# A change to a kernel

A Trainium2 kernel in raw Bass. Each change is traced through the code before it is run; then its result is given, and at the end why.

## The inputs

From the reference program:

~~~python
D_MODEL = 1024
BATCH = 1
SEQ = 1024
DEPTH = 1
N_BRANCHES = 4
BRANCH_WIDTH = D_MODEL // 4
RMS_EPS = 1e-6
CONV_WIDTH = 4
GLA_HEADS = 4
GLA_DV = BRANCH_WIDTH // GLA_HEADS
GLA_DK = GLA_DV // 2
GLA_RANK = 16
GLA_GATE_NORM = 16.0
GLA_CHUNK = 64
GLA_QK_W = GLA_HEADS * GLA_DK
GLA_V_W = GLA_HEADS * GLA_DV
LRU_WIDTH = BRANCH_WIDTH
LRU_BLOCKS = 4
LRU_C = 8.0
DIFF_HEADS = 4
DIFF_DV = BRANCH_WIDTH // DIFF_HEADS
DIFF_DH = DIFF_DV // 2
DIFF_QK_W = DIFF_HEADS * 2 * DIFF_DH
DIFF_V_W = DIFF_HEADS * DIFF_DV
Q_BLOCK = 128
GDN_HEADS = 4
GDN_DK = BRANCH_WIDTH // GDN_HEADS
GDN_DV = BRANCH_WIDTH // GDN_HEADS
GDN_CHUNK = 64
GDN_QK_W = GDN_HEADS * GDN_DK
GDN_V_W = GDN_HEADS * GDN_DV
IN_SPLITS = (GLA_QK_W, GLA_QK_W, GLA_V_W, GLA_V_W, 2 * GLA_RANK,
             LRU_WIDTH, LRU_WIDTH,
             DIFF_QK_W, DIFF_QK_W, DIFF_V_W,
             2 * GDN_QK_W + GDN_V_W, GDN_V_W, 4 * GDN_HEADS)
D_IN = sum(IN_SPLITS)
MEM_LEN = 256
XATTN_HEADS = 4
TOP_K = 2
~~~

The reference program's inputs, by name, type and shape:

~~~text
x: float32 [1, 1024, 1024]
mem: float32 [1, 256, 1024]
mix_norm: float32 [1, 1024]
w_in: float32 [1, 1024, 3120]
gla_lr_up: float32 [1, 2, 16, 128]
gla_lr_bias: float32 [1, 2, 128]
gla_norm: float32 [1, 64]
lru_conv_w: float32 [1, 4, 256]
lru_conv_b: float32 [1, 256]
lru_w_a: float32 [1, 2, 4, 64, 64]
lru_b_a: float32 [1, 2, 256]
lru_w_x: float32 [1, 2, 4, 64, 64]
lru_b_x: float32 [1, 2, 256]
lru_lambda: float32 [1, 2, 256]
diff_lq1: float32 [1, 32]
diff_lk1: float32 [1, 32]
diff_lq2: float32 [1, 32]
diff_lk2: float32 [1, 32]
diff_norm: float32 [1, 64]
gdn_conv_w: float32 [1, 4, 768]
gdn_a_log: float32 [1, 2, 4]
gdn_dt_bias: float32 [1, 2, 4]
gdn_norm: float32 [1, 64]
merge_w: float32 [1, 4, 1024, 1024]
merge_b: float32 [1, 4, 1024]
branch_up: float32 [1, 4, 256, 1024]
mix_out: float32 [1, 1024, 1024]
xattn_norm: float32 [1, 1024]
mem_norm: float32 [1, 1024]
xattn_wq: float32 [1, 1024, 1024]
xattn_wkv: float32 [1, 1024, 2048]
xattn_wo: float32 [1, 1024, 1024]
moe_norm: float32 [1, 1024]
moe_w_group: float32 [1, 1024, 4]
moe_b_group: float32 [1, 4]
moe_w_expert: float32 [1, 1024, 32]
moe_b_expert: float32 [1, 32]
moe_w1: float32 [1, 32, 1024, 512]
moe_w3: float32 [1, 32, 1024, 512]
moe_w2: float32 [1, 32, 512, 1024]
final_norm: float32 [1024]
~~~

## The kernel

This version passes the check below. Parts that the changes do not touch are left out, as marked.

~~~python
import math
from contextlib import ExitStack
import concourse.bass as bass
from concourse import mybir
P = 128
T = 1024
D = 1024
KT = D // P
TT = T // P
NH = 4
WS = 256.0
GSCALE = 1 / 16
NLAND = 4
EARLY = (2, 3, 4, 5)
LATE = (0, 3)
PSCALE = 16.0
NE = 32
NG = 4
GE = NE // NG
DE = D // 2
KE = DE // P
NOV = (2 * T - 1) // P
NBLK = NE + NOV
BATCHES = ((0, 3), (3, 6), (6, 8))
# ... lines 25 to 27 left out
U32 = mybir.dt.uint32
ALU = mybir.AluOpType
ACT = mybir.ActivationFunctionType
AX = mybir.AxisListType
EPS = 1e-6
LN_EXP = "natural_log_exp_and_others"
SILU = "silu_and_others"
GQ, GK, GV, GOG, GLR = 0, 128, 256, 512, 768
LX, LG = 800, 1056
DQ, DK, DV = 1312, 1568, 1824
NQKV, NZ, NBA = 2080, 2848, 3104
C_MERGEB = 0
C_LRB = 32
C_LCW = 34
C_LCB = 42
C_LBA = 44
C_LBX = 48
C_LAM = 52
C_GCW = 56
C_MGAIN = 80
NCOLS = 88
R_GLAN, R_DIFFN, R_GDNN = 0, 64, 128
R_ALOG, R_DTB = 192, 200
R_DL = 208
R_BG, R_BE = 336, 340
NROWS = 372
class Counter:
    def __init__(self, sem, name, known):
        self.sem, self.name, self.n, self.known, self.found = sem, name, 0, known, {}
    def mark(self, *key):
        self.n += 1
        assert key not in self.found, (self.name, key)
        self.found[key] = self.n
        return self.sem, 1
    def at(self, *key):
        if self.known is None:
            return self.sem, 1
        return self.sem, self.known[self.name][key]
    def last(self):
        return self.sem, self.n
def plan_panels(A):
    panels = []
    def kview(w):
        return w.rearrange("(k p) n -> p k n", p=P)
    def add(name, parts, groups):
        nk = max(k0 + s.shape[1] for s, k0, c0 in parts)
        panels.append(dict(name=name, parts=parts, nk=nk, groups=groups))
    w_in = kview(A["w_in"])
    def fm(name, c, n=2):
        return [(name, jt, half) for jt in range(n) for half in range(2)]
    def tm(name):
        return [(name, tp) for tp in range(TT // 2)]
    def proj(name, col, groups):
        add(name, [(w_in[:, :, col:col + 256], 0, 0)], groups)
    def merge(i):
        mw = kview(A["merge_w"][i])
        up = kview(A["branch_up"][i])
        for q in range(4) if i != 3 else LATE:
            pairs = [[(kind, i, 2 * q + jt, half) for half in range(2)] for jt in range(2) for kind in ("gate", "up")]
            if (i, q) != (3, 0):
                pairs = [[pairs[2 * jt][half], pairs[2 * jt + 1][half]] for jt in range(2) for half in range(2)]
            add(f"merge{i}{q}", [(mw[:, :, q * 256:q * 256 + 256], 0, 0), (up[:, :, q * 256:q * 256 + 256], KT, 0)],
                [kind for pair in pairs for kind in pair])
            if (i, q) == (3, 0):
                add("late3", [(up[:, :, 128 * j:128 * j + 256], j - EARLY[0], 0) for j in EARLY[::2]],
                    [("up", 3, j, half) for j in EARLY for half in range(2)])
    def early(*qs):
        for q in qs:
            add(f"early{q}", [(kview(A["merge_w"][3])[:, :, q * 256:q * 256 + 256], 0, 0)],
                [("gate", 3, 2 * q + jt, half) for jt in range(2) for half in range(2)])
# ... lines 98 to 130 left out
    at = [0]
    index = {p["name"]: i for i, p in enumerate(panels)}
    def parts_of(kind):
        return 1 if kind[0] == "up" else 4
# ... lines 135 to 169 left out
    for tt in range(TT // 2):
# ... lines 171 to 227 left out
    for tt in range(TT):
        late += [("norm_tile", "x1", tt)] + [None] * 3
    late += [None] * (64 + 32 + 18 - late.count(None))
    last = 2 * NH - 1
# ... lines 232 to 244 left out
def build(nc, A, out, known):
# ... lines 246 to 256 left out
    with ExitStack() as ctx:
        def sem(name):
            return ctx.enter_context(nc.semaphore(name))
        def counter(name):
            if name not in counters:
                counters[name] = Counter(sem(name), name, known)
            return counters[name]
        SB = ctx.enter_context(nc.sbuf_tensor("arena", [P, 52992], F32))
        PS = ctx.enter_context(nc.psum_tensor("psum", [P, 8, 512], F32))
        def f32(off, *shape):
            n = 1
            for s in shape:
                n *= s
            v = SB[:, off:off + n]
            if len(shape) == 2:
                v = v.rearrange("p (a b) -> p a b", b=shape[1])
            if len(shape) == 3:
                v = v.rearrange("p (a b c) -> p a b c", b=shape[1], c=shape[2])
            return v
        def f16(off, *shape):
            n = 1
            for s in shape:
                n *= s
            v = SB[:, off:off + n // 2].bitcast(F16)
            if len(shape) == 2:
                v = v.rearrange("p (a b) -> p a b", b=shape[1])
            if len(shape) == 3:
                v = v.rearrange("p (a b c) -> p a b c", b=shape[1], c=shape[2])
            return v
        at = [0]
        def take(n):
            at[0] += n
            return at[0] - n
# ... lines 290 to 296 left out
        H = (f16(take(4096), KT, T), f16(take(4096), KT, T))
        H_OFF = at[0] - 8192
        MG_OFF = take(8192)
        merged = f32(MG_OFF, KT, T)
        YP_OFF = take(4096)
        Y = [(f16(YP_OFF + 2048 * s, 2, T), f16(YP_OFF + 2048 * s + 1024, 2, T)) for s in range(2)]
        LAND = [f32(take(512), 2, 256) for _ in range(NLAND)]
        W = [(f16(take(1280), 10, 256), f16(take(1280), 10, 256)) for _ in range(2)]
        SG_OFF = take(2048)
        SG = [f32(SG_OFF + 512 * s, 512) for s in range(4)]
        gain_row = f32(SG_OFF, D)
        BR = take(0)
        BR_N = 52992 - BR
        X = f32(BR + 8192, TT, D)
        MP = (f16(BR, KT, T), f16(BR + 4096, KT, T))
        XH = [f32(BR + 16384 + 1024 * s, D) for s in range(2)]
        SQ = f32(BR + 18432, D)
        XSQ = f32(BR + 4104, D)
        sc0 = small
        def scol(n):
            nonlocal sc0
            sc0 += n
            assert sc0 <= 3840
            return f32(sc0 - n, n)
# ... lines 321 to 328 left out
        MEMT = (f16(MG_OFF, KT, 256), f16(MG_OFF + 1024, KT, 256))
        MEM = f32(YP_OFF, 2, D)
        XK = (f16(MG_OFF + 4096, KT, 256), f16(MG_OFF + 5120, KT, 256))
        XV = (f16(MG_OFF + 6144, 2, D), f16(MG_OFF + 7168, 2, D))
        H2 = H
        XQ = MP
        XO = XQ
        XP = [f32(YP_OFF + 1024 * s, 4, 256) for s in range(2)]
        XPT = [(f16(YP_OFF + 2048 + 1024 * s, 2, 512), f16(YP_OFF + 2560 + 1024 * s, 2, 512)) for s in range(2)]
        o = BR
        LXP = SB[:, o:o + 2056].rearrange("p (a b) -> p a b", b=1028)
        LU = f32(o + 2056, 2, T)
        LG_ = f32(o + 4104, 2, T)
        LHS = f32(o + 6152, 2, T)
        LR_, LI_, LA_, LTH, LM, LXI, LH1 = (f32(o + 8200 + 1024 * j, T) for j in range(7))
        LW = f32(MG_OFF, 8, P)
        GQK = f32(BR, 2, T)
        TA, TB, TC = (f32(BR + 2048 + 1024 * j, T) for j in range(3))
        GS = f32(BR + 2048, 64)
        GUP = f32(BR + 2048 + 64, 64)
        GST = [f32(BR + 5120 + 512 * s, 512) for s in range(2)]
        GBOTH = f32(BR + 8192, TT, 512)
        GO = f32(BR + 6144, TT, 256)
        GOGT = f32(BR + 8192, TT, 256)
        GTMP = f32(BR + 8192 + 2048, TT, 256)
        QT_ = f32(BR + 12288, T)
        KTM = f32(BR + 13312, TT, P)
        GSM = f32(BR + 14336, TT, 256)
        GLRT = f32(BR + 16384, T)
        GVT = f32(BR + 17408, TT, 256)
        LRUP = scol(256)
        g_em, g_ee, g_eem, g_mid, g_end = (scol(TT) for _ in range(5))
        DQT = (f16(BR, 2, T), f16(BR + 1024, 2, T))
        DKT = (f16(BR + 2048, 2, T), f16(BR + 3072, 2, T))
        DVT = (f16(BR + 4096, TT, 256), f16(BR + 5120, TT, 256))
        DO = f32(BR + 6144, TT, 256)
        DWH = f32(BR + 10112, 1920)
        DS = [f32(BR + 12032 + 2048 * s, 2, T) for s in range(2)]
        DAT = [(f16(BR + 16128 + 1024 * s, TT, P), f16(BR + 16640 + 1024 * s, TT, P)) for s in range(2)]
        QSTACK = (f16(BR + 8192, 2, T), f16(BR + 18176, 2, T))
        KSTACK = (f16(YP_OFF, 2, T), f16(YP_OFF + 1024, 2, T))
        DTMP = f32(BR + 16128, TT, 256)
# ... lines 371 to 375 left out
        NQ = f32(BR, 2, T)
        NK = f32(BR + 2048, 2, T)
        NKT = f32(BR + 4096, TT, 256)
        NVT = f32(BR + 6144, TT, 256)
        NO = f32(BR + 8192, TT, 256)
        NS = [f32(BR + 10240 + 256 * d, 2, P) for d in range(2)]
        OFF = ((slice(64, P), slice(0, 64)), (slice(0, 64), slice(64, P)))
        UN = BR + 11776
        LQ_OFF = (UN, YP_OFF + 2048)
        LQ = [f32(o, 2048) for o in LQ_OFF]
        NLT = [[f32(o + 1024 * d, NH, P) for d in range(2)] for o in LQ_OFF]
        NQT = [[f32(o + 1024 * d + 512, NH, P) for d in range(2)] for o in LQ_OFF]
        NX, NY, NZ_ = ([f32(UN + 2048 + 1536 * d + 512 * j, NH, P) for d in range(2)] for j in range(3))
        NKE, NKD, NWK, NQD, NVN = ([f32(UN + 5120 + 1280 * d + 256 * j, 2, P) for d in range(2)] for j in range(5))
        GDIAG = [f32(UN + 5120 + 1024 * b, 32, 32) for b in range(2)]
        XZC = [f32(BR + 10752 + 512 * s, 16, 32) for s in range(2)]
        INV_OFF = (BR + 8192, BR + 2048)
        NU = [f32(o, 32, 32) for o in INV_OFF]
        NUT = [f32(o + 1024, 32, 32) for o in INV_OFF]
        RAW = [SB[:, o:o + 2056].rearrange("p (a b) -> p a b", b=1028) for o in (UN, BR + 8184)]
        RAW_OF = {"nq": RAW[0], "nk": RAW[1], "nv": RAW[0]}
        NVF = f32(UN + 2056, 2, T)
        NSQ = f32(UN + 4104, 2, T)
        NZT = f32(UN, TT, 256)
        NTMP = f32(UN + 2048, TT, 256)
        assert UN + 7680 <= 52992, UN
        NBA_ = scol(128)
# ... lines 403 to 409 left out
        SLOT_OF = (0, 2, 1, 3)
        n_las, n_bes = n_t[2], n_t[3]
        LAS = n_las.rearrange("p (d c h) -> p d c h", d=2, c=TT)
        BES = n_bes.rearrange("p (d c h) -> p d c h", d=2, c=TT)
        BETA = n_beta.rearrange("p (d c h) -> p d c h", d=2, c=TT)
        LAd = n_la.rearrange("p (d c h) -> p d c h", d=2, c=TT)
        EG = n_eg.rearrange("p (k d c h) -> p k d c h", k=3, d=2, c=TT)
        CD = n_cd.rearrange("p (d c t) -> p d c t", d=2, c=TT)
        FIN = {
# ... lines 419 to 426 left out
        YSLOT = {1: 0, 0: 1, 2: 0, 3: 1}
        XLAND = [f32(H_OFF, KT, DE), f32(H_OFF + 4096, KT, DE), f32(H_OFF + 8192, KE, D)]
        XW = [tuple(f16(H_OFF + 12288 + 4096 * m + 2048 * s, *((KT, DE) if m < 2 else (KE, D))) for s in range(2)) for m in range(3)]
        XW_LAST = tuple(f16(H_OFF + 12288 + 2048 * s, KE, D) for s in range(2))
        XR = [f32(H_OFF + 24576 + 1024 * s, D) for s in range(2)]
        GU = f32(H_OFF + 26624, DE)
        GUT = tuple(f16(H_OFF + 27136 + 256 * s, KE, P) for s in range(2))
        assert H_OFF + 27648 <= SG_OFF
        o = SG_OFF + 1024
        WR = f32(o, KT, 36)
        K_INT = f32(o + 288, 88).bitcast(I32)
        K_F = f32(o + 376, 88)
        K_DESC, K_E, K_J, K_TOK = K_F[:, 0:32], K_F[:, 32:64], K_F[:, 64:80], K_F[:, 80:88]
        GATE = f32(o + 464, 2, TT)
        SLOT = f32(o + 480, 2, TT)
        SLOTU = f32(o + 496, 2 * TT).bitcast(U32)
        IDX = f32(o + 512, NBLK).bitcast(U32)
        OVI = f32(o + 561, 17).bitcast(I32)
        f_ss, f_r = f32(o + 580, TT), f32(o + 588, TT)
        K2_INT = f32(o + 600, NBLK + 1 + P).bitcast(I32)
        K2_F = f32(o + 776, NBLK + 1 + P)
        K_BLK, K_ROW = K2_F[:, 0:NBLK + 1], K2_F[:, NBLK + 1:NBLK + 1 + P]
        XT2 = [tuple(f16(BR + 16384 + 1024 * s + 512 * q, KT, P) for q in range(2)) for s in range(2)]
        XN = [f32(H_OFF + 16384 + 1024 * tt, D) for tt in range(TT)]
        WRP = tuple(scol(18 * KT).bitcast(F16).rearrange("p (k n) -> p k n", k=KT) for q in range(2))
        ST16, ONES16 = (scol(P // 2).bitcast(F16) for _ in range(2))
        XT = [tuple(f16(BR + 1024 * s + 512 * q, KT, P) for q in range(2)) for s in range(2)]
        YB = [f32(BR + 2048 + 1024 * s, 2, 512) for s in range(2)]
        SL = f32(BR + 4096, DE)
# ... lines 456 to 458 left out
        OH = f16(o + 1056, 2, TT, NE)
        r_pr = f32(o + 1312, 2 * TT, NE)
        t_tok = f16(o + 1824, 2, TT, NE)
        T_ROW = f16(o + 2080, 2 * TT, P)
        o += 3104
        r_lg, r_g4, r_w4, r_cnt, r_nov, r_inc, r_sb = (f32(o + 32 * j, NE) for j in range(7))
        r_gm, r_gs, r_m1, r_m2, r_x, r_ex, r_wm = (f32(o + 224 + 8 * j, TT) for j in range(7))
# ... lines 466 to 472 left out
        YG = [f32(H_OFF + 8192 * k, TT, D) for k in range(2)]
        XH_OUT = [YG[0][:, tt, :] for tt in range(TT)]
        WSRC = tuple(A[n].rearrange("e (p k) n -> p e k n", p=P) for n in ("w1", "w3", "w2"))
        XH_D, YROWS = A["xhat"], A["yrows"]
        def row_of(which, tt):
            return XH[tt % 2]
        def bc(ap, *shape):
            return ap.broadcast_to(list(shape))
        def heads(ap):
            return bc(ap.unsqueeze(2), P, NH, 64)
        def over(ap, n=NH):
            return bc(ap.unsqueeze(1), P, n, P)
# ... lines 485 to 487 left out
            def wt(c0, c1, k0=0):
                return [lambda k, q=q: w[q][:, k0 + k, c0:c1] for q in range(2)]
            def act(pair, c0, c1):
                return [lambda k, q=q: pair[q][:, k, c0:c1] for q in range(2)]
# ... lines 492 to 517 left out
        N_STACK = 16
# ... lines 519 to 523 left out
        def lo_of(c):
            return (pool_lo if c in pool_chunks else vec_lo).at(c)
        def emptied(g):
            kind = kind_of[g]
            if kind[0] in ("up", "mix", "wo", "wk", "wv", "wq", "dq", "dk", "dv"):
                return counter("vec_evac").at(g)
            return counter("act_evac").at(g)
        late = [n for n, k in enumerate(kind_of) if k[:2] == ("up", 3) and k[2] in EARLY]
        def bank_of(n):
            return PS[:, 2 + late.index(n) % 6 if n in late else n % 2, :]
        def bank_user(n):
            if n in late:
                return late[late.index(n) - 6] if late.index(n) >= 6 else -1
            return max([m for m in range(n) if m not in late and (n - m) % 2 == 0], default=-1)
# ... lines 538 to 543 left out
        def added(n):
            return counter("pool_merge" if kind_of[n][1] == 0 else "vec_merge").at(n)
        def gate_of(n):
            return g_of[("gate",) + kind_of[n][1:]]
        def up_of(n):
            return g_of[("up",) + kind_of[n][1:]]
        early = [n for n in gates if kind_of[n][1] == 3 and kind_of[n][2] in EARLY]
        def early_gate(kind):
            return f32(BR + 4096 * kind[3] + 512 * kind[2], 512)
# ... lines 553 to 555 left out
        N_PAR = 4
# ... lines 557 to 560 left out
        GAINS = ["x", "mem", "x1", "x2"]
# ... lines 562 to 568 left out
        LAST_MM = len(kind_of) - 1
        w_in = [[sem(f"w{n}_in{half}") for half in range(2)] for n in (1, 3, 2)]
        w_hi = [sem(f"w{n}_hi") for n in (1, 3, 2)]
        w_lo = [sem(f"w{n}_lo") for n in (1, 3, 2)]
        rows_in = [sem(f"rows_in{s}") for s in range(2)]
        y_out = [sem(f"y_out{s}") for s in range(2)]
        pe_xt, pe_a1, pe_a3, pe_gt, pe_y = (sem(f"expert_pe_{n}") for n in ("xt", "a1", "a3", "gt", "y"))
        pe_used = (pe_a1, pe_a3, pe_y)
        act_sl, act_xt, act_gt, act_y = (sem(f"expert_act_{n}") for n in ("silu", "xt", "gt", "y"))
        vec_g, vec_xt, vec_gt = (sem(f"expert_vec_{n}") for n in ("g", "xt", "gt"))
        y_in = [sem(f"y_in{tt}") for tt in range(TT)]
        out_done = sem("out_done")
        spare_rows = sem("spare_rows")
        def after(eng, semaphore, value):
            if not (isinstance(value, int) and value <= 0):
                eng.wait_ge(semaphore, value)
        def experts(eng, prologue, period, epilogue):
            prologue()
            period(0, 0, 0)
            period(1, 1, 0)
            with eng.Fori(1, NE // 2 - 1) as n:
                period(2 * n, 0, n)
                period(2 * n + 1, 1, n)
            period(NE - 2, 0, NE // 2 - 1)
            period(NE - 1, 1, NE // 2 - 1)
            epilogue()
        def known_to_be(e, last):
            return isinstance(e, int) and e == last
        def pieces(e, m):
            return XW_LAST if m == 2 and known_to_be(e, NE - 1) else XW[m]
        def half_of(w, half):
            n = w.shape[1] // 2
            return w[:, half * n:half * n + n, :]
        def make_hi(e, m, half):
            act = nc.scalar
            act.wait_ge(w_in[m][half], 16 * e + 16)
            if m == 2 and known_to_be(e, NE - 1):
                act.wait_ge(pe_a1, NE)
            elif half == 0:
                after(act, pe_used[m], (1, 1, 2)[m] * e)
            nc.scalar.activation(half_of(pieces(e, m)[0], half), half_of(XLAND[m], half), ACT.Copy, scale=WS).then_inc(w_hi[m], 1)
        def make_lo(e, m, half):
            nc.vector.wait_ge(w_hi[m], 2 * e + half + 1)
            hi, lo = pieces(e, m)
            nc.vector.scalar_tensor_tensor(half_of(lo, half), half_of(XLAND[m], half), WS, half_of(hi, half),
                                           ALU.mult, ALU.subtract).then_inc(w_lo[m], 1)
        def beyond(eng, body):
            number = eng.value_load(OVI[0:1, 16:17], min_val=0, max_val=NOV)
            with eng.Fori(0, NOV) as j:
                with eng.If(number > j):
                    body(j + NE, j)
            return number
        @block.tensor
        def _(pe):
            for step in schedule:
# ... lines 624 to 755 left out
                elif what == "diff_qk":
# ... lines 757 to 763 left out
                    for m in range(2):
                        if u:
                            pe.wait_ge(*v.at("max", u - 1, m))
                        for half in range(2):
                            mm = nc.tensor.matmul(PS[:, 2 + 2 * m + half, :], QSTACK[h % 2][:, m, qt * P:qt * P + P],
# ... lines 769 to 1026 left out
            def table_beyond():
                pe.wait_ge(*v.at("table_beyond"))
                for j in range(2 * TT):
                    mm = nc.tensor.matmul(PS[:, 7, 300:300 + NOV], T_ROW[:, j, :], t_blk[:, j, :], start=j == 0, stop=j == 2 * TT - 1)
                mm.then_inc(*q.mark("table_beyond"))
                down(NE - 1)
            def x_tr(e, s, n):
                pe.wait_ge(rows_in[s], 16 * n + 16)
                after(pe, act_xt, 2 * e)
                after(pe, vec_xt, 2 * e)
                xs = XR[s].rearrange("p (q k) -> p k q", k=KT)
                for k in range(KT):
                    tr = nc.tensor.transpose(PS[:, k // 4, (k % 4) * P:(k % 4) * P + P], xs[:, k, :], ident)
                    if k % 4 == 3:
                        tr.then_inc(pe_xt, 1)
            def product(bank, left, right, m, e, columns, done):
                n = right[0].shape[1]
                for k in range(n):
                    if k % (n // 2) == 0:
                        pe.wait_ge(w_lo[m], 2 * e + 1 + 2 * k // n)
                    for a, b in ((0, 0), (0, 1), (1, 0)):
                        mm = nc.tensor.matmul(PS[:, bank, :], left[a][:, k, :], right[b][:, k, columns],
                                              start=k + a + b == 0, stop=(k == n - 1 and a == 1))
                mm.then_inc(done, 1)
            def up(e, s, n):
                pe.wait_ge(act_xt, 2 * e + 2)
                pe.wait_ge(vec_xt, 2 * e + 2)
                after(pe, vec_g, e)
                product(2, XT[s], XW[0], 0, e, slice(0, DE), pe_a1)
                product(3, XT[s], XW[1], 1, e, slice(0, DE), pe_a3)
            def g_tr(e):
                pe.wait_ge(vec_g, e + 1)
                after(pe, vec_gt, e)
                gs = GU.rearrange("p (q k) -> p k q", k=KE)
                for k in range(KE):
                    tr = nc.tensor.transpose(PS[:, 4, k * P:k * P + P], gs[:, k, :], ident)
                tr.then_inc(pe_gt, 1)
            def down(e):
                pe.wait_ge(vec_gt, e + 1)
                after(pe, act_y, 2 * e)
                for half in range(2):
                    product(5 + half, GUT, pieces(e, 2), 2, e, slice(half * 512, half * 512 + 512), pe_y)
            def period(e, s, n):
                up(e, s, n)
                if not known_to_be(e, NE - 1):
                    x_tr(e + 1, 1 - s, n + s)
                if not known_to_be(e, 0):
                    down(e - 1)
                g_tr(e)
            def block_beyond(e, j):
                x_tr(e, 0, j + NE // 2)
                up(e, 0, j + NE // 2)
                g_tr(e)
                down(e)
# ... lines 1081 to 1084 left out
        def _(sp):
# ... lines 1086 to 1150 left out
            def load(e, m, done):
                for half in range(2):
                    sp.wait_ge(w_lo[m], 2 * done - 1 + half)
                    sp.dma_start(half_of(XLAND[m], half).unsqueeze(1), WSRC[m][:, bass.ds(e, 1), half * (KT, KT, KE)[m] // 2:(half + 1) * (KT, KT, KE)[m] // 2])\
                        .then_inc(w_in[m][half], 16)
            def ahead(e, s, n):
                for m in range(2):
                    if not (isinstance(e, int) and e >= NE - 2):
                        load(e + 2, m, e + 2)
                if not (known_to_be(e, 0) or known_to_be(e, NE - 1)):
                    load(e + 1, 2, e + 1)
            def load_beyond(e, j):
                expert = sp.value_load(OVI[0:1, bass.ds(j, 1)], min_val=0, max_val=NE - 1)
                for m in range(3):
                    load(expert, m, e)
            experts(sp, lambda: [load(1, m, 1) for m in range(3)], ahead, lambda: None)
            sp.wait_ge(*counter("vec_route").at("gates"))
            beyond(sp, load_beyond)
            for tt in range(TT):
                sp.wait_ge(*counter("vec_final").at("out", tt))
                sp.dma_start(out[tt * P:tt * P + P, :], XH_OUT[tt]).then_inc(out_done, 16)
            sp.wait_ge(out_done, 16 * TT)
        landed, n_land = {}, [0] * NLAND
        for i, p in enumerate(panels):
            for k in range(0, p["nk"], 2):
                c = chunk0[i] + k // 2
                n_land[c % NLAND] += 16 * sum(k0 <= k < k0 + s.shape[1] for s, k0, c0 in p["parts"])
                landed[c] = n_land[c % NLAND]
        @block.scalar
        def _(act):
            S = nc.scalar
            for step in schedule:
# ... lines 1183 to 1192 left out
                elif what == "evac":
# ... lines 1194 to 1201 left out
                    if name == "gate":
                        slot = gate_no[n] % 2
                        if gate_no[n] >= 2 and gates[gate_no[n] - 2] in early:
                            act.wait_ge(gate_out[slot], 16 * sum(m < n and gate_no[m] % 2 == slot for m in early))
                        elif gate_no[n] >= 2:
                            act.wait_ge(*counter("vec_evac").at(up_of(gates[gate_no[n] - 2])))
# ... lines 1208 to 1462 left out
                elif what == "diff_exp":
# ... lines 1464 to 1467 left out
                    for m in range(2):
                        act.wait_ge(*v.at("max", u, m))
                        S.activation(DS[u % 2][:, m, :], DS[u % 2][:, m, :], ACT.Exp, scale=-1.0,
                                     bias=d_mx[u % 2][:, m:m + 1], accum_out=d_l[u % 2][:, m:m + 1])\
# ... lines 1472 to 1660 left out
            act.wait_ge(*v.at("top_diff"))
            S.activation(r_ex, r_x, ACT.Exp).then_inc(*a.mark("top_exp"))
            S.preload_act_table_set(SILU)
            for m in (1, 2):
# ... lines 1665 to 1668 left out
            def silu(e):
                act.wait_ge(pe_a1, e + 1)
                after(act, vec_g, e)
                S.activation(SL, PS[:, 2, :], ACT.Silu, scale=1 / WS).then_inc(act_sl, 1)
            def x_copy(e, s):
                for half in range(2):
                    act.wait_ge(pe_xt, 2 * e + 1 + half)
                    S.activation(XT[s][0][:, 4 * half:4 * half + 4, :], PS[:, half, :].rearrange("p (k n) -> p k n", k=4),
                                 ACT.Copy).then_inc(act_xt, 1)
            def y_copy(e, s, n):
                after(act, y_out[s], 16 * n)
                for half in range(2):
                    act.wait_ge(pe_y, 2 * e + 1 + half)
                    S.activation(YB[s][:, half, :], PS[:, 5 + half, :], ACT.Copy, scale=1 / (WS * GSCALE)).then_inc(act_y, 1)
                act.wait_ge(act_y, 2 * e + 2)
                S.dma_start(YROWS[bass.ds(e * P, P), :], YB[s].rearrange("p a b -> p (a b)")).then_inc(y_out[s], 16)
            def g_copy(e):
                act.wait_ge(pe_gt, e + 1)
                S.activation(GUT[0], PS[:, 4, :].rearrange("p (k n) -> p k n", k=KE), ACT.Copy).then_inc(act_gt, 1)
# ... lines 1688 to 1706 left out
            def block_beyond(e, j):
                for m in range(3):
                    make_hi(e, m, 0)
                    make_hi(e, m, 1)
                x_copy(e, 0)
                silu(e)
                g_copy(e)
                y_copy(e, 0, j + NE // 2)
# ... lines 1715 to 1719 left out
            for t0, t1 in BATCHES:
                for tt in range(t0, t1):
                    act.wait_ge(*v.at("sum", tt))
                    S.activation(YG[1][:, tt, :], X[:, tt, :], ACT.Square, accum_out=f_ss[:, tt:tt + 1]).then_inc(*a.mark("sq", tt))
                act.wait_ge(*a.last())
                S.activation(f_r[:, t0:t1], f_ss[:, t0:t1], ACT.Ln, scale=1 / D, bias=eps_col).then_inc(*a.mark("ln", t0))
# ... lines 1726 to 1728 left out
        def _(dve):
            V = nc.vector
            def log1p(x, z, q, s, c, key, half=1.0):
                dve.wait_ge(*c.last())
                V.tensor_scalar(z, x, 2.0, None, ALU.add).then_inc(*c.mark(key, "d"))
                dve.wait_ge(*c.last())
                V.reciprocal(z, z).then_inc(*c.mark(key, "r"))
                dve.wait_ge(*c.last())
                V.tensor_tensor(z, z, x, ALU.mult).then_inc(*c.mark(key, "z"))
# ... lines 1738 to 1749 left out
            for step in schedule:
# ... lines 1751 to 1891 left out
                elif what == "lru_pre":
# ... lines 1893 to 1896 left out
                    dve.wait_ge(*v.last())
                    V.tensor_tensor(l_t, lam, l_q, ALU.min).then_inc(*v.mark("nabs"))
                    dve.wait_ge(*counter("act_lru").at("e"))
                    log1p(l_e, l_z, l_q, l_s, v, "log1p")
                    V.tensor_scalar(l_q, lam, -1.0, 0.0, ALU.mult, ALU.max).then_inc(*v.mark("relu"))
                    dve.wait_ge(*v.last())
                    V.tensor_tensor(l_s, l_s, l_q, ALU.add).then_inc(*v.mark("sp"))
# ... lines 1904 to 1949 left out
                elif what == "gla_scan":
# ... lines 1951 to 1953 left out
                    dve.wait_ge(*v.at("z", d))
                    V.scalar_tensor_tensor(TA, TA, 0.0, TB, ALU.max, ALU.add).then_inc(*v.mark("sp", d))
                    dve.wait_ge(*v.last())
                    for c in range(TT):
# ... lines 1958 to 1979 left out
                elif what == "gla_s":
# ... lines 1981 to 2002 left out
                    V.scalar_tensor_tensor(st.rearrange("p (h n) -> p h n", h=NH), PS[:, 2:6, 0:P], 3e38,
                                           over(inc_b if d else inc_f), ALU.min, ALU.mult).then_inc(*v.mark("st", d, i))
                elif what == "gla_o":
                    d, i = step[1:]
# ... lines 2007 to 2056 left out
                elif what == "diff_qk":
# ... lines 2058 to 2060 left out
                    if qt == 0:
                        dve.wait_ge(*a.at("w"))
                        if u:
                            dve.wait_ge(*v.at("max", u - 1, 1))
                        slope = 2.0 ** (-8.0 / NH)
                        V.tensor_scalar(DWH, DWH, slope if h else -slope * 32 ** 0.5, None, ALU.mult).then_inc(*v.mark("wh", h))
                        dve.wait_ge(*v.last())
                    for m in range(2):
# ... lines 2069 to 2072 left out
                        V.tensor_tensor_reduce(out=DS[u % 2][:, m, :], in0=PS[:, 2 + 2 * m:4 + 2 * m, :].rearrange("p a b -> p (a b)"),
                                               in1=DWH[:, 896 - P * qt:896 - P * qt + T], scale=-32 ** -0.5, scalar=3e38,
                                               op0=ALU.add, op1=ALU.min, accum_out=d_mx[u % 2][:, m:m + 1])\
                            .then_inc(*v.mark("max", u, m))
                elif what == "diff_comb":
                    u = step[1]
                    v, a, q = counter("vec_diff"), counter("act_diff"), counter("pe_diff")
                    dve.wait_ge(*a.at("p", u, 1))
                    if u >= 2:
                        dve.wait_ge(*a.at("o", u - 2))
                    V.reciprocal(d_rl[u % 2], d_l[u % 2]).then_inc(*v.mark("rl", u))
                    dve.wait_ge(*v.last())
                    V.scalar_tensor_tensor(d_c[u % 2], d_l[u % 2][:, 0:1], d_rl[u % 2][:, 1:2], d_lam[:, 3:4], ALU.mult, ALU.mult)\
# ... lines 2086 to 2121 left out
                elif what == "gdn_scal":
# ... lines 2123 to 2132 left out
                    dve.wait_ge(*v.last())
                    V.tensor_tensor(n_t[1], n_t[0], n_t[2], ALU.min).then_inc(*v.mark("nabs"))
                    dve.wait_ge(*a.at("e"))
                    log1p(n_t[1], n_t[2], n_t[3], n_la, v, "log1p")
                    V.scalar_tensor_tensor(n_t[0], n_t[0], 0.0, n_la, ALU.max, ALU.add).then_inc(*v.mark("sp"))
                    dve.wait_ge(*v.last())
                    dve.wait_ge(*a.at("al"))
# ... lines 2140 to 2142 left out
                elif what == "gdn_gam":
                    v, a = counter("vec_gdnp"), counter("act_gdnp")
                    dve.wait_ge(*a.at("eg"))
                    for by_slot, by_head in ((n_las, n_la), (n_bes, n_beta)):
                        for u in range(2):
                            V.tensor_copy(by_slot.rearrange("p (a u t) -> p a u t", u=2, t=2)[:, :, u, :],
                                          by_head.rearrange("p (a t u) -> p a t u", t=2, u=2)[:, :, :, u])\
                                .then_inc(*v.mark("slots", by_slot is n_bes, u))
                    for par in range(2):
                        hp = slice(64 * par, 64 * par + 64)
# ... lines 2153 to 2155 left out
                elif what == "gdn_a":
# ... lines 2157 to 2159 left out
                    for d in range(2):
                        c = i if d == 0 else TT - 1 - i
                        B1, B2 = (PS[:, 3 + 3 * d + b, :].rearrange("p (h n) -> p h n", h=NH) for b in range(2))
                        if part == 1:
# ... lines 2164 to 2169 left out
                            BB = PS[:, 3 + 3 * d:5 + 3 * d, :]
# ... lines 2171 to 2175 left out
                elif what == "gdn_inv":
                    b, first_row, next_row = step[1:]
                    v = counter("vec_gdn")
                    U, UT = NU[b], NUT[b]
# ... lines 2180 to 2247 left out
                elif what == "xattn_n":
                    g = step[1]
                    v, a, q = (counter(f"{e}_xattn") for e in ("vec", "act", "pe"))
                    for j in range(2):
                        dve.wait_ge(*a.at("p", g, 2 * j + 1))
                        V.reciprocal(x_l[g % 2][:, 2 * j:2 * j + 2], x_l[g % 2][:, 2 * j:2 * j + 2]).then_inc(*v.mark("rl", g, j))
                        dve.wait_ge(*v.last())
                        V.tensor_tensor(XP[g % 2][:, 2 * j:2 * j + 2, :], XP[g % 2][:, 2 * j:2 * j + 2, :],
# ... lines 2256 to 2275 left out
            NEG = 1e30
            def then(instruction, *key):
                instruction.then_inc(*v.mark(*key))
                dve.wait_ge(*v.last())
            def first(dst, diff, w, n, key):
                then(V.scalar_tensor_tensor(w, diff, 0.0, bc(K_DESC[:, 32 - n:32].unsqueeze(1), P, TT, n), ALU.is_ge, ALU.mult), *key, "weighted")
                then(V.tensor_reduce(r_wm, w, AX.X, ALU.max), *key, "first")
                then(V.tensor_tensor(dst, w, bc(r_wm.unsqueeze(2), P, TT, n), ALU.is_equal), *key, "one")
# ... lines 2284 to 2323 left out
            def slots_and_gates():
# ... lines 2325 to 2334 left out
                then(V.tensor_tensor(r_pos, pos, r_mk, ALU.add), "rank_shifted")
                then(V.scalar_tensor_tensor(r_pos, bc(K_E.unsqueeze(1), P, TT, NE), float(P), r_pos, ALU.mult, ALU.add), "slots")
                then(V.tensor_tensor(by_choice, chosen, bc(r_pos.rearrange("p t e -> p (t e)").unsqueeze(1), P, 2, TT * NE), ALU.mult), "slot_of")
                slots = SLOT.rearrange("p k t -> p (k t)")
                then(V.tensor_reduce(slots, r_pr, AX.X, ALU.add), "slot")
                then(V.tensor_tensor(t_ge, bc(slots.unsqueeze(2), P, 2 * TT, NOV + 1), bc(K_BLK[:, NE:].unsqueeze(1), P, 2 * TT, NOV + 1), ALU.is_ge),
                     "slot_ge")
                then(V.tensor_reduce(t_sum, t_ge[:, :, 0:NOV], AX.X, ALU.add), "slot_block")
                then(V.scalar_tensor_tensor(t_row, t_sum, -float(P), slots, ALU.mult, ALU.add), "slot_row")
                then(V.tensor_scalar(t_row, t_row, -float(P * (NE - 1)), None, ALU.add), "slot_row0")
                dve.wait_ge(*a.at("top_exp"))
                then(V.tensor_copy(SLOTU, slots), "slots_int")
                then(V.tensor_reduce(r_gs, e4, AX.X, ALU.add), "group_sum")
                then(V.tensor_scalar(r_gm, r_ex, 1.0, None, ALU.add), "pair_sum")
                then(V.tensor_tensor(r_gs, r_gs, r_gm, ALU.mult), "sums")
                then(V.reciprocal(GATE[:, 0, :], r_gs), "gate0")
                then(V.tensor_tensor(GATE[:, 1, :], GATE[:, 0, :], r_ex, ALU.mult), "gate1")
                then(V.tensor_tensor(r_cmp, bc(K_J.unsqueeze(2), P, 16, NE), bc(r_inc.unsqueeze(1), P, 16, NE), ALU.is_ge), "ends")
                then(V.tensor_reduce(r_ov[:, 0:16], r_cmp, AX.X, ALU.add), "owners")
                then(V.tensor_copy(r_ov[:, 16:17], r_inc[:, NE - 1:NE]), "number")
                then(V.tensor_copy(OVI, r_ov), "owners_int")
            def rows_beyond():
                then(V.tensor_tensor(T_ROW, bc(K_ROW.unsqueeze(1), P, 2 * TT, P), bc(t_row.unsqueeze(2), P, 2 * TT, P), ALU.is_equal),
                     "slot_row_one")
                then(V.tensor_tensor(t_blk, t_ge[:, :, 0:NOV], t_ge[:, :, 1:NOV + 1], ALU.subtract), "slot_block_one")
                for k in range(2):
                    blk = t_blk[:, k * TT:k * TT + TT, :]
                    then(V.tensor_tensor(blk, blk, bc(K_TOK.unsqueeze(2), P, TT, NOV), ALU.mult), "table_beyond" if k else "table_beyond0")
            def index_beyond():
                dve.wait_ge(*q.at("table_beyond"))
                then(V.tensor_copy(IDX[:, NE:NBLK], PS[:, 7, 300:300 + NOV]), "gates")
            def g_mul(e):
                dve.wait_ge(act_sl, e + 1)
                dve.wait_ge(pe_a3, e + 1)
                after(dve, pe_gt, e)
                V.scalar_tensor_tensor(GU, PS[:, 3, :], GSCALE / WS, SL, ALU.mult, ALU.mult).then_inc(vec_g, 1)
            def x_copy(e, s):
                for half in range(2):
                    dve.wait_ge(act_xt, 2 * e + 1 + half)
                    ks = slice(4 * half, 4 * half + 4)
                    V.tensor_tensor(XT[s][1][:, ks, :], PS[:, half, :].rearrange("p (k n) -> p k n", k=4), XT[s][0][:, ks, :],
                                    ALU.subtract).then_inc(vec_xt, 1)
            def g_copy(e):
                dve.wait_ge(act_gt, e + 1)
                V.tensor_tensor(GUT[1], PS[:, 4, :].rearrange("p (k n) -> p k n", k=KE), GUT[0], ALU.subtract).then_inc(vec_gt, 1)
# ... lines 2380 to 2398 left out
            def first_rows():
                x_copy(0, 0)
                slots_and_gates()
            def block_beyond(e, j):
                for m in range(3):
                    make_lo(e, m, 0)
                    make_lo(e, m, 1)
                x_copy(e, 0)
                g_mul(e)
                g_copy(e)
            experts(dve, first_rows, period, index_beyond)
            beyond(dve, block_beyond)
            v, a = counter("vec_final"), counter("act_final")
            def sums(t0, t1):
                for tt in range(t0, t1):
                    dve.wait_ge(y_in[tt], 32)
                    for k in range(2):
                        V.scalar_tensor_tensor(X[:, tt, :], YG[k][:, tt, :], GATE[:, k, tt:tt + 1], X[:, tt, :], ALU.mult, ALU.add)\
                            .then_inc(*v.mark(*(("sum", tt) if k else ("sum0", tt))))
                        if k == 0:
                            dve.wait_ge(*v.last())
            def results(t0, t1):
                dve.wait_ge(*a.at("r", t0))
                for tt in range(t0, t1):
                    V.scalar_tensor_tensor(XH_OUT[tt], X[:, tt, :], f_r[:, tt:tt + 1], gain_row, ALU.mult, ALU.mult)\
                        .then_inc(*v.mark("out", tt))
            dve.wait_ge(gain_in, 16 * (len(GAINS) + 1))
            sums(*BATCHES[0])
            for b in range(1, len(BATCHES)):
                sums(*BATCHES[b])
                results(*BATCHES[b - 1])
            results(*BATCHES[-1])
        @block.gpsimd
        def _(pool):
            G = nc.gpsimd
            c = counter("pool_const")
            def select(dst, src, pattern, base, ch, op, fill, key):
                G.affine_select(out=dst, in_=src, compare_op=op, fill=fill, base=base, pattern=pattern, channel_multiplier=ch)\
                    .then_inc(*c.mark(*key))
# ... lines 2438 to 2441 left out
            ZERO_ROW = f32(YP_OFF, D)
# ... lines 2443 to 2466 left out
            for d in range(2):
                for lv in (5,):
                    B = 2 ** lv
# ... lines 2470 to 2476 left out
            for step in schedule:
# ... lines 2478 to 2520 left out
                elif what == "mm" and kind_of[gid[step[1], step[2]]] == ("nq", 0, 0) and step[3] == 0:
                    po = counter("pool_gdnp")
                    pool.wait_ge(*counter("pe_diff").at("tr", NH * TT - 1, 1))
                    pool.wait_ge(*counter("vec_diff").at("max", NH * TT - 1, 1))
                    G.memset(RAW[0][:, :, 0:2], 0.0).then_inc(*po.mark("pad0"))
                    G.memset(RAW[0][:, :, 2 + T:4 + T], 0.0).then_inc(*po.mark("pad"))
# ... lines 2527 to 2552 left out
                    def spread(dst, of, d):
                        src = XZC[s][:, 8 * of + 4 * d:8 * of + 4 * d + 4, :]
                        return G.tensor_tensor(dst.rearrange("p h (b c) -> p h b c", b=4), bc(src.unsqueeze(2), P, NH, 4, 32),
                                               bc(blk_of.unsqueeze(1).unsqueeze(3), P, NH, 4, 32), ALU.mult)
# ... lines 2557 to 2590 left out
            pool.wait_ge(*v.at("index"))
            for e in range(NE):
                after(pool, pe_xt, 2 * (e - 1))
                G.indirect_dma_start(XR[e % 2], None, XH_D, bass.IndirectOffsetOnAxis(IDX[:, e:e + 1], 0)).then_inc(rows_in[e % 2], 16)
            pool.wait_ge(*v.at("gates"))
            number = pool.value_load(OVI[0:1, 16:17], min_val=0, max_val=NOV)
            pool.wait_ge(y_out[1], 16 * NE // 2)
            pool.wait_ge(y_out[0], 16 * NE // 2)
            with pool.If(number > 0):
                for j in range(NOV):
                    with pool.If(number > j):
                        G.indirect_dma_start(XR[0], None, XH_D, bass.IndirectOffsetOnAxis(IDX[:, NE + j:NE + j + 1], 0)).then_inc(rows_in[0], 16)
                        pool.wait_ge(y_out[0], 16 * NE // 2 + 16 * (j + 1))
            for tt in range(TT):
                for k in range(2):
                    G.indirect_dma_start(YG[k][:, tt, :], None, YROWS, bass.IndirectOffsetOnAxis(SLOTU[:, k * TT + tt:k * TT + tt + 1], 0))\
                        .then_inc(y_in[tt], 16)
    return {n: k.found for n, k in counters.items()}
def pack_small(inputs, np):
    cols = np.zeros((P, NCOLS), np.float32)
    cols[:, C_MGAIN:C_MGAIN + KT] = inputs["moe_norm"][0].reshape(KT, P).T
    cols[:, C_MERGEB:C_MERGEB + 32] = inputs["merge_b"][0].reshape(4 * KT, P).T
    cols[:, C_LRB:C_LRB + 2] = inputs["gla_lr_bias"][0].T
    cols[:, C_LCW:C_LCW + 8] = inputs["lru_conv_w"][0].reshape(4, 2, P).transpose(2, 1, 0).reshape(P, 8)
    cols[:, C_LCB:C_LCB + 2] = inputs["lru_conv_b"][0].reshape(2, P).T
    cols[:, C_LBA:C_LBA + 4] = inputs["lru_b_a"][0].reshape(4, P).T
    cols[:, C_LBX:C_LBX + 4] = inputs["lru_b_x"][0].reshape(4, P).T
    cols[:, C_LAM:C_LAM + 4] = inputs["lru_lambda"][0].reshape(4, P).T
    cols[:, C_GCW:C_GCW + 24] = inputs["gdn_conv_w"][0].reshape(4, 6, P).transpose(2, 1, 0).reshape(P, 24)
    rows = np.concatenate([
        inputs["gla_norm"][0], inputs["diff_norm"][0], inputs["gdn_norm"][0], inputs["gdn_a_log"][0].ravel(),
        inputs["gdn_dt_bias"][0].ravel(), inputs["diff_lq1"][0], inputs["diff_lk1"][0], inputs["diff_lq2"][0],
        inputs["diff_lk2"][0], inputs["moe_b_group"][0], inputs["moe_b_expert"][0]])
    lru_w = np.zeros((P, 8, P), np.float32)
    for d in range(2):
        for gate, name in enumerate(("lru_w_a", "lru_w_x")):
            for b in range(4):
                s = slice(64 * (b % 2), 64 * (b % 2) + 64)
                lru_w[s, 4 * d + 2 * gate + b // 2, s] = inputs[name][0, d, b]
    lr_up = np.zeros((32, 256), np.float32)
    for d in range(2):
        lr_up[16 * d:16 * d + 16, P * d:P * d + P] = inputs["gla_lr_up"][0, d]
    router_w = np.concatenate([inputs["moe_w_group"][0], inputs["moe_w_expert"][0]], axis=1)
    gains = np.stack([inputs["mix_norm"][0], inputs["mem_norm"][0], inputs["xattn_norm"][0], inputs["moe_norm"][0], inputs["final_norm"]])
    return {"cols": cols, "rows": rows, "lru_w": lru_w, "lr_up": lr_up, "gains": gains, "router_w": router_w}
def kernel(**inputs):
# ... lines 2637 to 2646 left out
    def program(known):
        nc = _bacc.Bacc("TRN2", target_bir_lowering=False, num_devices=1)
        A = {n[3:-5]: nc.dram_tensor(n, v.shape, mybir.dt.from_np(v.dtype), kind="ExternalInput").ap()
             for n, v in arrays.items()}
        out = nc.dram_tensor("out_0_dram", (1, T, D), F32, kind="ExternalOutput").ap()
        A["gdn_lq"] = nc.dram_tensor("gdn_lq", (TT, P, 2048), F32, kind="Internal").ap()
        A["early_gates"] = nc.dram_tensor("early_gates", (2 * len(EARLY), P, 512), F32, kind="Internal").ap()
        A["gdn_diag"] = nc.dram_tensor("gdn_diag", (2, 32, 4096), F32, kind="Internal").ap()
        A["gdn_inv"] = nc.dram_tensor("gdn_inv", (2, 2, 32, 4096), F32, kind="Internal").ap()
        A["xhat"] = nc.dram_tensor("xhat", (T, D), F32, kind="Internal").ap()
        A["yrows"] = nc.dram_tensor("yrows", (NBLK * P, D), F32, kind="Internal").ap()
        return nc, build(nc, A, out[0], known)
# ... lines 2659 to 2662 left out
~~~

## The check

Each version is built for the chip and then run in the instruction-level simulator with its race detector on. The run must end, and the outputs must be finite and agree with the reference within bounds. A version can fail by a data race, a semaphore race, a deadlock, NaN or inf, wrong values, a read of memory that it has not written, or a refusal by the build. The simulator fills memory that was never written with NaN and refuses most reads of bytes that still belong to an earlier tile.

## Change 1, to the kernel above

~~~diff
--- before.py
+++ after.py
@@ -443,6 +443,8 @@
         IDX = f32(o + 512, NBLK).bitcast(U32)
         OVI = f32(o + 561, 17).bitcast(I32)
         f_ss, f_r = f32(o + 580, TT), f32(o + 588, TT)
+        SLOT_SORTED, swapped = f32(o + 580, 2, TT), SLOT[:, 1, :]
+        SLOT_EARLY = f32(o + 580, TT).bitcast(U32)
         K2_INT = f32(o + 600, NBLK + 1 + P).bitcast(I32)
         K2_F = f32(o + 776, NBLK + 1 + P)
         K_BLK, K_ROW = K2_F[:, 0:NBLK + 1], K2_F[:, NBLK + 1:NBLK + 1 + P]
@@ -579,6 +581,7 @@
         y_in = [sem(f"y_in{tt}") for tt in range(TT)]
         out_done = sem("out_done")
         spare_rows = sem("spare_rows")
+        low_again = sem("low_rows_again")
         def after(eng, semaphore, value):
             if not (isinstance(value, int) and value <= 0):
                 eng.wait_ge(semaphore, value)
@@ -1165,6 +1168,8 @@
                     load(expert, m, e)
             experts(sp, lambda: [load(1, m, 1) for m in range(3)], ahead, lambda: None)
             sp.wait_ge(*counter("vec_route").at("gates"))
+            for tt in range(TT):
+                sp.wait_ge(y_in[tt], 16)
             beyond(sp, load_beyond)
             for tt in range(TT):
                 sp.wait_ge(*counter("vec_final").at("out", tt))
@@ -2343,12 +2348,24 @@
                 then(V.scalar_tensor_tensor(t_row, t_sum, -float(P), slots, ALU.mult, ALU.add), "slot_row")
                 then(V.tensor_scalar(t_row, t_row, -float(P * (NE - 1)), None, ALU.add), "slot_row0")
                 dve.wait_ge(*a.at("top_exp"))
-                then(V.tensor_copy(SLOTU, slots), "slots_int")
+                then(V.tensor_tensor(SLOT_SORTED[:, 0, :], SLOT[:, 0, :], SLOT[:, 1, :], ALU.min), "slot_low")
+                then(V.tensor_tensor(SLOT_SORTED[:, 1, :], SLOT[:, 0, :], SLOT[:, 1, :], ALU.max), "slot_high")
+                then(V.tensor_copy(SLOTU, SLOT_SORTED.rearrange("p k t -> p (k t)")), "slots_int")
+                then(V.tensor_tensor(swapped, SLOT[:, 0, :], SLOT[:, 1, :], ALU.is_gt), "swapped")
+                then(V.tensor_scalar(SLOT[:, 0, :], SLOT_SORTED[:, 0, :], float(P * (NE - 1) - 1), None, ALU.min), "slot_early")
+                then(V.tensor_copy(SLOT_EARLY, SLOT[:, 0, :]), "slots_early_int")
                 then(V.tensor_reduce(r_gs, e4, AX.X, ALU.add), "group_sum")
                 then(V.tensor_scalar(r_gm, r_ex, 1.0, None, ALU.add), "pair_sum")
                 then(V.tensor_tensor(r_gs, r_gs, r_gm, ALU.mult), "sums")
-                then(V.reciprocal(GATE[:, 0, :], r_gs), "gate0")
-                then(V.tensor_tensor(GATE[:, 1, :], GATE[:, 0, :], r_ex, ALU.mult), "gate1")
+                then(V.reciprocal(r_gs, r_gs), "gate0")
+                then(V.tensor_tensor(r_gm, r_gs, r_ex, ALU.mult), "gate1")
+                then(V.tensor_tensor(GATE[:, 0, :], r_gm, swapped, ALU.mult), "low_of_1")
+                then(V.tensor_tensor(GATE[:, 1, :], r_gs, swapped, ALU.mult), "high_of_0")
+                then(V.tensor_scalar(swapped, swapped, -1.0, 1.0, ALU.mult, ALU.add), "not_swapped")
+                then(V.tensor_tensor(r_gs, r_gs, swapped, ALU.mult), "low_of_0")
+                then(V.tensor_tensor(r_gm, r_gm, swapped, ALU.mult), "high_of_1")
+                then(V.tensor_tensor(GATE[:, 0, :], GATE[:, 0, :], r_gs, ALU.add), "gate_low")
+                then(V.tensor_tensor(GATE[:, 1, :], GATE[:, 1, :], r_gm, ALU.add), "gate_high")
                 then(V.tensor_tensor(r_cmp, bc(K_J.unsqueeze(2), P, 16, NE), bc(r_inc.unsqueeze(1), P, 16, NE), ALU.is_ge), "ends")
                 then(V.tensor_reduce(r_ov[:, 0:16], r_cmp, AX.X, ALU.add), "owners")
                 then(V.tensor_copy(r_ov[:, 16:17], r_inc[:, NE - 1:NE]), "number")
@@ -2412,17 +2429,19 @@
             def sums(t0, t1):
                 for tt in range(t0, t1):
                     dve.wait_ge(y_in[tt], 32)
-                    for k in range(2):
-                        V.scalar_tensor_tensor(X[:, tt, :], YG[k][:, tt, :], GATE[:, k, tt:tt + 1], X[:, tt, :], ALU.mult, ALU.add)\
-                            .then_inc(*v.mark(*(("sum", tt) if k else ("sum0", tt))))
-                        if k == 0:
-                            dve.wait_ge(*v.last())
+                    V.scalar_tensor_tensor(X[:, tt, :], YG[1][:, tt, :], GATE[:, 1, tt:tt + 1], YG[0][:, tt, :], ALU.mult, ALU.add)\
+                        .then_inc(*v.mark("sum", tt))
             def results(t0, t1):
                 dve.wait_ge(*a.at("r", t0))
                 for tt in range(t0, t1):
                     V.scalar_tensor_tensor(XH_OUT[tt], X[:, tt, :], f_r[:, tt:tt + 1], gain_row, ALU.mult, ALU.mult)\
                         .then_inc(*v.mark("out", tt))
             dve.wait_ge(gain_in, 16 * (len(GAINS) + 1))
+            for tt in range(TT):
+                dve.wait_ge(y_in[tt], 16)
+                V.scalar_tensor_tensor(YG[0][:, tt, :], YG[0][:, tt, :], GATE[:, 0, tt:tt + 1], X[:, tt, :], ALU.mult, ALU.add)\
+                    .then_inc(*v.mark("low", tt))
+            dve.wait_ge(*v.last())
             sums(*BATCHES[0])
             for b in range(1, len(BATCHES)):
                 sums(*BATCHES[b])
@@ -2594,17 +2613,33 @@
                 G.indirect_dma_start(XR[e % 2], None, XH_D, bass.IndirectOffsetOnAxis(IDX[:, e:e + 1], 0)).then_inc(rows_in[e % 2], 16)
             pool.wait_ge(*v.at("gates"))
             number = pool.value_load(OVI[0:1, 16:17], min_val=0, max_val=NOV)
+            pool.wait_ge(y_out[1], 16 * (NE // 2 - 1))
+            pool.wait_ge(y_out[0], 16 * NE // 2)
+            for m in range(2):
+                pool.wait_ge(w_lo[m], 2 * NE)
+                pool.wait_ge(w_hi[m], 2 * NE)
+            for tt in range(TT):
+                G.indirect_dma_start(YG[0][:, tt, :], None, YROWS[0:P * (NE - 1), :], bass.IndirectOffsetOnAxis(SLOT_EARLY[:, tt:tt + 1], 0))\
+                    .then_inc(y_in[tt], 16)
             pool.wait_ge(y_out[1], 16 * NE // 2)
-            pool.wait_ge(y_out[0], 16 * NE // 2)
             with pool.If(number > 0):
                 for j in range(NOV):
                     with pool.If(number > j):
                         G.indirect_dma_start(XR[0], None, XH_D, bass.IndirectOffsetOnAxis(IDX[:, NE + j:NE + j + 1], 0)).then_inc(rows_in[0], 16)
                         pool.wait_ge(y_out[0], 16 * NE // 2 + 16 * (j + 1))
+                pool.wait_ge(*counter("vec_final").at("low", TT - 1))
+                for tt in range(TT):
+                    G.indirect_dma_start(YG[0][:, tt, :], None, YROWS, bass.IndirectOffsetOnAxis(SLOTU[:, tt:tt + 1], 0)).then_inc(low_again, 16)
+                pool.wait_ge(low_again, 16 * TT)
+                po = counter("pool_final")
+                for tt in range(TT):
+                    G.tensor_scalar(YG[0][:, tt, :], YG[0][:, tt, :], GATE[:, 0, tt:tt + 1], None, ALU.mult).then_inc(*po.mark("scaled", tt))
+                    pool.wait_ge(*po.last())
+                    G.tensor_tensor(YG[0][:, tt, :], YG[0][:, tt, :], X[:, tt, :], ALU.add).then_inc(*po.mark("low", tt))
+                pool.wait_ge(*po.last())
             for tt in range(TT):
-                for k in range(2):
-                    G.indirect_dma_start(YG[k][:, tt, :], None, YROWS, bass.IndirectOffsetOnAxis(SLOTU[:, k * TT + tt:k * TT + tt + 1], 0))\
-                        .then_inc(y_in[tt], 16)
+                G.indirect_dma_start(YG[1][:, tt, :], None, YROWS, bass.IndirectOffsetOnAxis(SLOTU[:, TT + tt:TT + tt + 1], 0))\
+                    .then_inc(y_in[tt], 16)
     return {n: k.found for n, k in counters.items()}
 def pack_small(inputs, np):
     cols = np.zeros((P, NCOLS), np.float32)
~~~

### Trace

1. The diff, hunk by hunk.
- Arena: adds `SLOT_SORTED` (o+580..595), `SLOT_EARLY` (o+580..587) and `swapped` = `SLOT[:, 1, :]`. `f_ss` is o+580..587 and `f_r` is o+588..595.
- New semaphore `low_again`.
- SP: eight waits `y_in[tt]` >= 16 before `beyond(sp, load_beyond)`.
- `slots_and_gates`: sorts the two slots, makes clamped early indices, and permutes the gates.
- DVE tail: new "low" ops write `YG[0]` after `y_in[tt]` >= 16. `sums` becomes one op per tile.
- Pool tail: early gathers into `YG[0]` (`y_in[tt]` += 16), then a repair path under `number > 0`, then `YG[1]` gathers (`y_in[tt]` += 16).

2. Space for the new views. `SLOT_SORTED` takes 16 words and ends at o+596, while `K2_INT` starts at o+600 and `OVI` ends at o+578. In the printed layout it overlaps `f_ss`/`f_r`.

3. Order in the slot code. "slot_low" and "slot_high" read SLOT into `SLOT_SORTED`, and "slots_int" copies both halves to `SLOTU`. "swapped" then overwrites `SLOT[:, 1, :]` in place, after both sorts have read it. "slot_early" reads `SLOT_SORTED[:, 0, :]`, and "slots_early_int" overwrites that half. Each `then` waits for its own increment. `t_row` was computed earlier, so it still has the original slots.

4. Are the gates right? With swapped = 1, low is choice 1: `GATE[0]` = gate1·1 + gate0·0 and `GATE[1]` = gate0·1 + gate1·0. With swapped = 0 the products give gate0 and gate1. The values are right up to rounding. Parts of `slots_and_gates` are left out, and these new lines are all printed.

5. Are the early indices valid? The clamp is 128·31 − 1 = 3967, and `YROWS[0:P * (NE - 1), :]` has 3968 rows. With number = 0 the two chosen experts differ, so the lower is at most 30 and the clamp changes nothing. With number > 0 a low slot may be 3968 or more. Then a wrong but written row is fetched, and the repair path fetches again with `SLOTU`.

6. Are those rows written? The pool waits `y_out[0]` >= 256 (experts 0, 2..30) and `y_out[1]` >= 240 (experts 1..29). Can expert 31's store fill the 240? Its `y_copy` has `after(act, y_out[s], 16 * n)`; with n = 15 it waits for 240 before issuing. The call itself lies in an omitted line. The store of rows 3968..4095 is disjoint from the sliced source.

7. Who else uses `YG[0]`'s bytes, H_OFF..H_OFF+8191? They are `XLAND[0]` and `XLAND[1]`. The pool waits `w_lo[m]` >= 64 and `w_hi[m]` >= 64 for m = 0, 1, so both halves of expert 31 have been read by ACT and DVE. XW starts at +12288 and stays clear. Further loads come only from `load_beyond`, which SP holds behind `y_in[tt]` >= 16. That fence is as good as the count, which step 11 examines.

8. The beyond path, number = 1. SP overwrites `YG[0]` with weights. DVE finishes `beyond`, having passed `w_hi` and produced `w_lo`, and its "low" ops then turn those finite weights into finite junk. The pool waits for `("low", TT - 1)`, gathers again on `low_again`, and waits 128, the full total of eight DMAs. It scales, waits, and adds X. `pool.wait_ge(*po.last())` precedes the `YG[1]` gathers, so DVE's `y_in[tt]` >= 32 also covers the repair. X is first written by "sum", after that. GpSimd operands are all SBUF fp32, with a [P, 1] scalar.

9. Is there a deadlock? The early gathers need `gates`, y stores and weight conversions. SP needs the early gathers. DVE "low" needs those and the gains. The repair needs "low", and "sum" needs the `YG[1]` gathers. No cycle.

10. `YG[1]` is +8192..16383: `XLAND[2]` and XW[0]/`XW_LAST`. Its gathers still come after `y_out[1]` >= 256 and the earlier `y_out[0]` >= 256. Expert 31's store follows both halves of `pe_y`, so `XW_LAST` has been consumed. ACT's Square into `YG[1]` follows "sum". The removed "sum0" wait went with the second in-place op on X; `dve.wait_ge(*v.last())` now orders all "low" writes before the first sum.

11. Can `y_in[tt]` >= 16 be met by something other than the early gather? There are two increments: the early gather and the `YG[1]` gather, 16 each. Take number = 0, tt = 0. The pool issues early gathers 0..7 and waits `y_out[1]` >= 256. That wait depends on expert 31's PE, ACT and store work, and no line in that chain waits on `y_in`. The `If` is skipped. The pool then issues the `YG[1]` gather for tt = 0 on the same `y_in[0]`. No pool wait shows that the early gather has landed.

12. Does one SWDGE queue close this? The Trainium skill's DMA page says each of 16 engines posts its own +1 and that they finish independently. It warns that with two DMAs in flight on one semaphore, a wait for the first one's count can pass on early completions of the second. Fifteen engines done with gather one, plus one of them done with gather two, give 16 while the sixteenth engine's part of `YG[0]` is missing. Queue position therefore does not close it. The old code waited only for 32, the total of both, where the mixture does not matter.

13. Does some other edge make the early gather finish first? DVE's wait for 16 in the "low" loop is not a predecessor of the `YG[1]` issue when number = 0, since the pool's wait on "low" is inside the `If`. SP's wait for 16 has no successor that gates the pool there either. Both waits can see increments from two unordered DMAs. With number > 0 the chain through "low" does close it, for every tt.

14. Consequences if the count mixes: "low" could read `YG[0]` before it lands, and `f_ss` could be written over `SLOT_EARLY` too soon. These follow from the same ambiguous wait, so the semaphore fault is the root. In time the gap is usually long, because expert 31's tail lies between, so values would probably be right in a run.

15. Weighing. Layout, gates, clamp, repair and cycles close. The open place is `dve.wait_ge(y_in[tt], 16)` (and SP's twin) against a second, unordered +16 from the `YG[1]` gather. A detector that checks which increments can meet a wait should report it. A looser one, which treats gathers of one queue as ordered, would let the change pass. The forecast is a semaphore race on `y_in`.

Verdict before the run: it fails with a semaphore race (chance of passing: 36 in 100).

### Result

The version failed with a semaphore race.

~~~text
SemaphoreRace: Pool (I-18891) increments semaphore 174:y_in0 from 16 to 32 and is not ordered after SP (I-11940)'s wait for it >= 16, which can be met by Pool (I-18691) (incremented it to 16) and also by this update: on hardware the wait may pass after either.
~~~

## Trying a fix

Step 11 found it, step 12 ruled out queue order: I-18691 is the early gather, I-18891 the `YG[1]` gather taking `y_in0` from 16 to 32, I-11940 SP's wait. Pool must see 16 before each second gather; that mends DVE's twin and all eight tiles too.

~~~diff
--- before.py
+++ after.py
@@ -2639,4 +2639,5 @@
                 pool.wait_ge(*po.last())
             for tt in range(TT):
+                pool.wait_ge(y_in[tt], 16)
                 G.indirect_dma_start(YG[1][:, tt, :], None, YROWS, bass.IndirectOffsetOnAxis(SLOTU[:, TT + tt:TT + tt + 1], 0))\
                     .then_inc(y_in[tt], 16)
~~~

Only the early gather can meet Pool's new wait, so the second increment is ordered after the one that SP and DVE count, whichever of them waits later. The totals stay 16 and 32, no semaphore is added, and the early gather depends on nothing behind the wait, so no cycle arises. The remaining risk is a fault the first one hid, in the reused `YG[0]` bytes or the omitted lines; the printed ordering makes that the smaller likelihood. Chance of passing: 87 in 100.

The patched version passed the check.

The run confirms that the wait suffices for the checker; the patched version was not run on a chip. The patch cures the fault and keeps all of the change. With `number` = 0 it gives up overlap between a tile's early gather and its `YG[1]` gather. With `number` > 0 the wait on "low" already gave that order. A separate semaphore for each tile's early gather would also serve.

## Why change 1 failed

The rule that decides the case is in the message and in the Trainium skill's DMA page: a SWDGE DMA posts its 16 as separate +1s from 16 engines, so a count of 16 names one gather only if the other cannot yet have posted. An increment that a wait did not count is safe when it is ordered after the wait, or after the increments that the wait counted; here it was ordered after neither.

The passing kernel waited only for 32, the total of both gathers.

A chip could be harmed, though likely rarely, and this was not run. With `number` = 0 SP's wait guards no load, but DVE's twin, which the message does not name, lets "low" read `YG[0]` before all of it has landed.

The trace in hindsight. The forecast was right. Steps 11 to 13 decided it. Step 14 is false in "`f_ss` could be written over `SLOT_EARLY` too soon": ACT writes `f_ss[:, tt:tt + 1]` only after `("sum", tt)`, and that sum waits for `y_in[tt]` >= 32, the full total of both gathers, so that tile's early gather has finished. The result settles step 15's doubt whether the detector would treat gathers of one queue as ordered. The patched version keeps the clamp, the gate swap and the `number` > 0 path and passes, which supports steps 3 to 10 for the path that the run took. By step 13 the reported race is open only with `number` = 0, so the run was likely of that kind, and its pass does not test the repair of step 8. Step 6 rested on left-out lines for the call of `y_copy`.

To carry over. When a change adds a wait for a partial count on a DMA semaphore that was only awaited at its total, check that every later DMA on that semaphore is issued after that wait has passed, or after the counted DMAs have finished, on every branch, the skipped `If` included.
